# A change to a kernel

A Trainium2 kernel in raw Bass. Each change is traced through the code before it is run; then its result is given, and at the end why.

## The inputs

From the reference program:

~~~python
D_MODEL = 1024
BATCH = 1
SEQ = 256
DEPTH = 2
HEAD_DIM = 64
N_HEADS_MOBA = 4
N_HEADS_FOX = 4
N_HEADS_MLA = 4
N_HEADS_DIL = 4
W_MOBA = N_HEADS_MOBA * HEAD_DIM
W_FOX = N_HEADS_FOX * HEAD_DIM
W_DIL = N_HEADS_DIL * HEAD_DIM
MOBA_BLOCK = 256
MOBA_TOPK = 3
MOBA_Q_CHUNK = 64
Q_BLOCK = 128
MLA_Q_RANK = 192
MLA_KV_RANK = 128
MLA_NOPE_DIM = 64
MLA_ROPE_DIM = 32
MLA_V_DIM = 64
MLA_Q_UP = N_HEADS_MLA * (MLA_NOPE_DIM + MLA_ROPE_DIM)
MLA_KV_UP = N_HEADS_MLA * (MLA_NOPE_DIM + MLA_V_DIM)
W_MLA = N_HEADS_MLA * MLA_V_DIM
DILATED_CONFIGS = ((128, 1), (512, 4), (2048, 16))
ROPE_THETA = 10000.0
RMS_EPS = 1e-6
D_FF = -(-8 * D_MODEL // (3 * 256)) * 256
IN_SIZES = (3 * W_MOBA, 3 * W_FOX, N_HEADS_FOX, MLA_Q_RANK, MLA_KV_RANK, MLA_ROPE_DIM, 3 * W_DIL)
D_IN = 3 * W_MOBA + 3 * W_FOX + N_HEADS_FOX + MLA_Q_RANK + MLA_KV_RANK + MLA_ROPE_DIM + 3 * W_DIL
MIX_WIDTH = W_MOBA + W_FOX + W_MLA + W_DIL
CHUNK = 64
D_FF_2 = 2816
CONV_W = D_MODEL
CONV_K = 3
def setup_inputs(seed=0):
    out = dict(first_inputs(seed))
    for name, value in second_inputs(seed + 1).items():
        if name != "x":
            out[name + "_2"] = value
    return out
def setup_inputs(seed=0):
    import zlib
    import numpy as np
    out = dict(_drawn_inputs(seed))
    spreads = {}
    factors = {'g_mla_q': 8.0,
     'g_mla_kv': 5.022,
     'ffn1_post_2': 3.288,
     'b_gate_2': 26.604,
     'b_pool_group_2': 8.0,
     'pool_scale_2': 2.949,
     'ffn2_pre_2': 2.682,
     'ffn2_post_2': 3.986}
    for name, (base, spread) in spreads.items():
        noise = np.random.default_rng([zlib.crc32(name.encode()), seed]).standard_normal(out[name].shape)
        drawn = base * np.exp(spread * noise) if base else spread * noise
        out[name] = __import__('jax').numpy.asarray(drawn.astype(out[name].dtype))
    for name, factor in factors.items():
        out[name] = (out[name] * factor).astype(out[name].dtype)
    return out
~~~

## The kernel

This version passes the check below. Parts that the changes do not touch are left out, as marked.

~~~python
from contextlib import ExitStack
import numpy as np
import concourse.bass as bass
from concourse import mybir
F32 = mybir.dt.float32
F32R = mybir.dt.float32r
BF16 = mybir.dt.bfloat16
I32 = mybir.dt.int32
ALU = mybir.AluOpType
ACT = mybir.ActivationFunctionType
AX_X = mybir.AxisListType.X
P = 128
S = 256
# ... lines 14 to 17 left out
NJ = DFF // FC
LAYERS = 2
H = 4
HD = 64
# ... lines 22 to 26 left out
NEG = 1.0e30
ROPE_THETA = 10000.0
# ... lines 29 to 33 left out
W, R = 4, 3
UNIT = 2048
LAT0, MQ0, MV, DQ0, UPS, DV, FQ0, FV = 0, 2, 4, 5, 7, 8, 9, 11
# ... lines 37 to 75 left out
M0, M1, D0, D1, L0, F0, L1, F1 = range(8)
# ... lines 77 to 79 left out
def build(nc, A, out):
    with ExitStack() as ctx:
        def sb(name, shape, dt=F32):
            return ctx.enter_context(nc.sbuf_tensor(name, shape, dt))
        def sem(name):
            return ctx.enter_context(nc.semaphore(name))
        def two(name):
            return [sem(f"{name}{t}") for t in range(2)]
        Dp = ctx.enter_context(nc.psum_tensor("Dp", [P, 2048], F32))
        Gp = ctx.enter_context(nc.psum_tensor("Gp", [P, 1024], F32))
        Tp = ctx.enter_context(nc.psum_tensor("Tp", [P, 1024], F32))
# ... lines 91 to 94 left out
        def T(b, n=512, p=P):
            return Tp[0:p, b * 512:b * 512 + n]
# ... lines 97 to 116 left out
        ident = sb("ident", [P, P])
        prm = sb("prm", [P, 160])
        st = sb("st", [P, 81])
        sm = sb("sm", [P, 4, 32])
        causal = sb("causal", [P, S])
        dilm = sb("dilm", [P, S])
        dilc = sb("dilc", [P, S])
        upper = sb("upper", [P, 2, P])
        band = sb("band", [P, 4, 384])
        posi = sb("posi", [P, 2], I32)
        cosh = sb("cosh", [P, 2, 32])
        sinh = sb("sinh", [P, 2, 32])
        cosr = sb("cosr", [P, 2, 16])
        sinr = sb("sinr", [P, 2, 16])
        Z = sb("Z", [P, 10968])
        half = st[:, 0:2]
# ... lines 133 to 171 left out
        freq = Z[:, 2248:2280]
        red = Z[:, 2304:2368].rearrange("p (t d) -> p t d", t=2)
        cred = Z[:, 2368:2432].rearrange("p (t d) -> p t d", t=2)
        ang = Z[:, 2432:2496].rearrange("p (t d) -> p t d", t=2)
        trn = Z[:, 2496:2560].rearrange("p (t d) -> p t d", t=2)
        posf = Z[:, 2560:2562]
        rows_a, rows_b = Z[:, 2600:2728], Z[0:32, 2728:2856]
        dist = Z[:, 3000:3256].bitcast(I32)
        back = Z[:, 4296:4552].bitcast(I32)
        low = Z[:, 3256:3512].bitcast(I32)
        ok = Z[:, 3512:3768]
# ... lines 183 to 192 left out
        bgate = Z[:, 8192:10240]
        loaded = [sem(f"loaded{i}") for i in range(R)]
# ... lines 195 to 204 stand in the diff
        x_out = sem("x_out")
        y_c0, ysq, ygd = two("y_c0"), two("ysq"), two("ygd")
        ysum, yrs, xr = two("ysum"), two("yrs"), two("xr")
        xt, gn, ahi, alo = two("xt"), two("gn"), two("ahi"), two("alo")
        xsq, xsum, xrs = two("xsq"), two("xsum"), two("xrs")
        silu, fm, tf, fhi, flo = two("silu"), two("fm"), two("tf"), two("fhi"), two("flo")
        lat_out, pfree, kvo = two("lat_out"), two("pfree"), two("kvo")
# ... lines 212 to 216 left out
        fg_dve, fg_act, fg_sum, cum_put = sem("fg_dve"), sem("fg_act"), sem("fg_sum"), sem("cum_put")
        qk_t, q_out, k_out = sem("qk_t"), sem("q_out"), sem("k_out")
        s_done, masked, maxed, neg_max = sem("s_done"), sem("masked"), sem("maxed"), sem("neg_max")
        p_ready, dil_p, dil_s, recd = sem("p_ready"), sem("dil_p"), sem("dil_s"), sem("recd")
        p_turned, pT_act, pT_dve = sem("p_turned"), sem("pT_act"), sem("pT_dve")
        o_done, o_norm, o_turned, o_hi, o_lo = (sem("o_done"), sem("o_norm"), sem("o_turned"), sem("o_hi"),
                                                sem("o_lo"))
        z_act, z_dve, sig = two("z_act"), two("z_dve"), two("sig")
        pooled, d_hi, d_lo = sem("pooled"), sem("d_hi"), sem("d_lo")
        yp_f, yp_hi, yp_lo = sem("yp_f"), sem("yp_hi"), sem("yp_lo")
        u_turned, u_out, tap0, taps = sem("u_turned"), sem("u_out"), sem("tap0"), sem("taps")
        b_turned, conv, cv_hi, cv_lo = sem("b_turned"), sem("conv"), sem("cv_hi"), sem("cv_lo")
# ... lines 229 to 288 left out
        def o_turn_bank(n):
            if n == L0:
                return T(1, 256)
            return G(1, 256) if n == F1 else T(0, 256)
# ... lines 293 to 295 left out
            return sum(1 + ITEM[m][1] for m in range(n))
        block = ctx.enter_context(nc.Block())
# ... lines 298 to 311 stand in the diff
                r = raw[g % R][:, 0:4 * n].rearrange("p (k n) -> p k n", k=4)
                put(g, [(r[:, 2 * e:2 * e + 2, :], w[l, :, 4 * h + 2 * e:4 * h + 2 * e + 2, c0:c0 + n])
                        for e in range(2)])
            def all_rows(g, w, l, c0):
                r = raw[g % R][:, :].rearrange("p (k n) -> p k n", k=NK)
# ... lines 317 to 381 left out
            for t in range(2):
                for c in range(2):
                    sp.wait_ge(xr[t], 2 * STAGES - 1 + c)
                    sp.dma_start(ov[:, t, 512 * c:512 * c + 512], x[:, t, 512 * c:512 * c + 512]).then_inc(x_out, 16)
# ... lines 386 to 396 stand in the diff
                pool.wait_ge(xsum[t], s + 1)
                pool.tensor_tensor(rsx[:, t:t + 1], tx[:, t:t + 1], half[:, 0:1], ALU.pow).then_inc(xrs[t], 1)
            def y_rstd(t, s):
                eps = EPS * (4.0 if s in HALVED else 1.0)
                pool.wait_ge(ysq[t], 2 * s + 1)
                pool.tensor_scalar(ssy[:, 2 * t:2 * t + 1], ssy[:, 2 * t:2 * t + 1], eps, None, ALU.add
# ... lines 403 to 408 left out
                pool.tensor_tensor(rsy[:, t:t + 1], sy[:, t:t + 1], half[:, 0:1], ALU.pow).then_inc(yrs[t], 1)
            def lat_rstd(t, l):
                pool.wait_ge(lsq[t], 2 * l + 2)
                pool.tensor_scalar(ssm[:, 2 * t:2 * t + 2], ssm[:, 2 * t:2 * t + 2], EPS, None, ALU.add
                                   ).then_inc(lsum[t], 1)
                pool.wait_ge(lsum[t], l + 1)
                pool.tensor_tensor(rsm[:, 2 * t:2 * t + 2], ssm[:, 2 * t:2 * t + 2], half, ALU.pow
                                   ).then_inc(lrs[t], 1)
            def augment(t, l):
                pool.memset(zf[t][:, 0, :, HD + 1:HD + 2], 1.0)
# ... lines 419 to 438 stand in the diff
                for dst, n in ((gmla[:, 0:QR], "g_mla_q"), (gmla[:, QR:QR + KVR], "g_mla_kv"),
                               (bfor[:, :], "b_forget")):
                    pool.dma_start(dst, A[n][l].partition_broadcast(P)).then_inc(gmla_in, 16)
                lat_rstd(0, l)
                x_rstd(1, s)
                pool.dma_start(gp[0][:, :], A["g_post_mix"][l].partition_broadcast(P)).then_inc(gains_in[0], 16)
                pool.dma_start(gp[1][:, :], A["g_post_ffn"][l].partition_broadcast(P)).then_inc(gains_in[0], 16)
# ... lines 446 to 455 left out
                if l == 0:
                    pool.iota(bback, pattern=[[1, S]], base=0, channel_multiplier=-1).then_inc(iotas, 1)
                    pool.iota(bcount, pattern=[[1, S]], base=1, channel_multiplier=0).then_inc(iotas, 1)
                for t in range(2):
                    y_rstd(t, s)
            for l in range(LAYERS):
# ... lines 462 to 464 left out
                for j, n in enumerate(("ffn1_post_2", "mix_post_2", "ffn2_post_2")):
                    pool.dma_start(gp[j][:, :], A[n][l].partition_broadcast(P)).then_inc(gains_in[1], 16)
# ... lines 467 to 471 left out
                pool.dma_start(bgate, A["b_gate_2"][l].partition_broadcast(P)).then_inc(bgate_in, 16)
# ... lines 473 to 480 left out
        def _(act):
            act.dma_start(rows_a[0:16, :], A["g_pre_mix"].rearrange("l (k p) -> (l k) p", p=P)).then_inc(first_par, 16)
            act.dma_start(posi[:, :], A["positions"].rearrange("a (t p) -> p (a t)", p=P),
                          allow_slow_non_contiguous=True).then_inc(pos_loaded, 16)
            def cast(g, c0, n, rows=P):
# ... lines 486 to 492 stand in the diff
                    if l:
                        act.wait_ge(pg_done, 4 * l[0] + 4)
# ... lines 495 to 499 left out
                elif g == base1(l[0]) + UPS:
                    cast(g, 0, 512)
# ... lines 502 to 507 stand in the diff
                elif g == base1(l[0]) + UPS:
                    cast(g, 512, 768, QRH)
                else:
                    cast(g, 2 * LAT, 2 * LAT)
            def refill(freed):
                g = freed + W
                if g <= LAST:
                    hi_a(g)
                    hi_b(g)
# ... lines 517 to 526 left out
                                     ).then_inc(ysq[t], 1)
            def turned_hi(t, c, s):
                act.wait_ge(gn[t], 2 * s + c + 1)
# ... lines 530 to 536 stand in the diff
                                     accum_out=ssx[:, t:t + 1]).then_inc(xsq[t], 1)
            def boundary(s, last, after_squares, after_refill, first_eviction):
                square_y(0, 0, s, last)
# ... lines 540 to 585 left out
                    ffn_step(1, F, k - 2, g0)
                    refill(g0 + k - 2)
# ... lines 588 to 604 stand in the diff
            def latents(t, l):
                act.wait_ge(xrs[t], s_mix1(l) + 1)
                act.wait_ge(done[t], used(base1(l) + LAT0 + 1))
                nc.scalar.activation(ZL(t), D(t, 1, LAT), ACT.Copy, scale=rsx[:, t:t + 1]).then_inc(lat_out[t], 1)
                act.wait_ge(lat_out[t], l + 1)
                for j, (c0, n) in enumerate(((H, QR), (H + QR, KVR))):
                    nc.scalar.activation(lat_junk[:, 2 * t + j, 0:n], ZL(t, c0, n), ACT.Square, scale=float(n) ** -0.5,
                                         accum_out=ssm[:, 2 * t + j:2 * t + j + 1]).then_inc(lsq[t], 1)
            def latents_hi(t, l):
                act.wait_ge(lt[t], l + 1)
                nc.scalar.activation(b_hi[0:QRH, 5:7, tile(t)], T(1, 256, QRH).rearrange("p (k s) -> p k s", k=2),
                                     ACT.Copy).then_inc(lhi[t], 1)
                nc.scalar.activation(b_hi[:, 7, tile(t)], T(1)[:, 256:384], ACT.Copy).then_inc(lhi[t], 1)
            def ups(t, l):
# ... lines 619 to 621 left out
                nc.scalar.activation(vm[:, t, :, :], kv[:, :, 1, :], ACT.Copy).then_inc(kvo[t], 1)
                nc.scalar.activation(zq[:, t, :, :], D(t, 0, 384).rearrange("p (h d) -> p h d", h=H), ACT.Copy
                                     ).then_inc(pfree[t], 1)
            def values_moba(t, l):
                mix1_eviction(t, 2, l, ZM(t, 512, 256), D(t, 0, 256))
# ... lines 627 to 632 left out
            def q_turned(n, l):
                dq = pick(n)[0]
                act.wait_ge(qk_t, 16 * l + 2 * n + 1)
                nc.scalar.activation(qT[0:dq], T(0, 512, dq).rearrange("p (h s) -> p h s", h=H), ACT.Copy
                                     ).then_inc(q_out, 1)
# ... lines 638 to 644 left out
            def p_out(n, l):
# ... lines 646 to 651 left out
                nc.scalar.activation(pT[0], src.rearrange("p (h s) -> p h s", h=H), ACT.Copy).then_inc(pT_act, 1)
            def heads_hi(n, l):
# ... lines 654 to 656 left out
                nc.scalar.activation(b_hi[:, c:c + 2, tile(t)], o_turn_bank(n).rearrange("p (k s) -> p k s", k=2),
                                     ACT.Copy).then_inc(o_hi, 1)
# ... lines 659 to 669 stand in the diff
                nc.scalar.activation(fg[3], fg[4], ACT.Ln).then_inc(fg_act, 1)
                refill(b + 2)
                softmax(M0, l)
                latents_hi(1, l)
                refill(b + 3)
                p_out(M0, l)
# ... lines 676 to 726 left out
            def mix2_eviction(t, q, i, l, dst):
# ... lines 728 to 731 left out
                nc.scalar.activation(dst, D(t, q % 2), ACT.Copy, scale=rsx[:, t:t + 1]).then_inc(z_act[t], 1)
            def mixing2(l):
# ... lines 734 to 744 left out
                def u_copy(i):
                    act.wait_ge(u_turned, 4 * l + i + 1)
                    t, c = divmod(i, 2)
                    nc.scalar.activation(quad(cols_of(ZE), c, t), by4(quarter_bank(i)), ACT.Copy).then_inc(u_out, 1)
# ... lines 749 to 757 left out
                def gated_hi(t, c):
                    act.wait_ge(gt[t], 2 * l + c + 1)
                    nc.scalar.activation(quad(b_hi, c, t), by4(turn_bank(t, c)), ACT.Copy).then_inc(ghi[t], 1)
# ... lines 761 to 801 left out
                for k in range(NK):
                    nc.scalar.activation(cols_of(ZA)[:, k, :], cols_of(ZE)[:, k, :], ACT.Copy,
                                         scale=prm[:, 80 + 24 * l + 16 + k:80 + 24 * l + 17 + k]).then_inc(tap0, 1)
# ... lines 805 to 830 left out
                gated_hi(1, 1)
                refill(b + 33)
# ... lines 833 to 850 stand in the diff
                g0 = b + FFN1
                boundary(s, g0 - 1, *hooks, lambda: ffn_step(0, f_1(l), 1, g0))
                swiglu(f_1(l), g0)
                if l + 1 < LAYERS:
                    end_of_ffn(s_ffn1(l), f_1(l), g0, lambda: latents(0, l + 1))
# ... lines 856 to 866 left out
        def _(dve):
# ... lines 868 to 872 left out
            def lo(g, e):
                dve.wait_ge(hi_done, 2 * g + e + 1)
                if any(g == base1(l) + UPS for l in range(LAYERS)):
                    if e == 0:
                        low_part(g, 0, 512)
                    else:
                        low_part(g, 512, 768, QRH)
                elif any(g in (base1(l), base1(l) + 1) for l in range(LAYERS)):
                    low_part(g, 2 * LAT * e, 2 * LAT)
                else:
                    low_part(g, 1024 * e, 1024)
            def refill(freed):
                for e in range(2):
                    if freed + W <= LAST:
                        lo(freed + W, e)
# ... lines 888 to 914 left out
            def gained(t, c, s):
                dve.wait_ge(xt[t], 2 * s + c + 1)
                if t == 1:
                    dve.wait_ge(alo[0], 2 * s + c + 1)
                elif s:
                    dve.wait_ge(alo[1], 2 * s - 1 + c)
                g0 = gain_col(s) + 4 * c
                V.tensor_tensor(by4(stage[:, c, :]), by4(turn_bank(t, c)),
                                prm[:, g0:g0 + 4].unsqueeze(2).broadcast_to([P, 4, P]), ALU.mult).then_inc(gn[t], 1)
            def turned_lo(t, c, s):
                dve.wait_ge(ahi[t], 2 * s + c + 1)
                V.tensor_tensor(quad(a_lo, c, t), by4(stage[:, c, :]), quad(a_hi, c, t).bitcast(F32), ALU.subtract
                                ).then_inc(alo[t], 1)
# ... lines 928 to 982 left out
            def nothing():
                pass
# ... lines 985 to 1034 stand in the diff
                for j, dil in enumerate((4, 16)):
                    V.tensor_scalar(low, dist, dil - 1, None, ALU.bitwise_and).then_inc(mask_step, 1)
                    dve.wait_ge(mask_step, 3 + 3 * j)
                    V.tensor_scalar(dilm[:, :], low, 0.0, None, ALU.is_equal).then_inc(mask_step, 1)
                    dve.wait_ge(mask_step, 4 + 3 * j)
                    V.tensor_tensor(dilc[:, :], dilc[:, :], dilm[:, :], ALU.add).then_inc(mask_step, 1)
                    dve.wait_ge(mask_step, 5 + 3 * j)
# ... lines 1042 to 1053 stand in the diff
                V.tensor_scalar(bw2[:, 0:P], bcount[:, 0:P], float(w), None, ALU.min).then_inc(band_step, 1)
                dve.wait_ge(band_step, n + 3)
# ... lines 1056 to 1060 left out
                V.tensor_scalar(band[:, g, S:384], bw1[:, 0:P], 1.0 / w, None, ALU.mult).then_inc(band_step, 1)
                dve.wait_ge(band_step, n + 7)
                V.tensor_tensor(band[:, g, 0:P], band[:, g, 0:P], ident[:, :], ALU.subtract).then_inc(band_step, 1)
# ... lines 1064 to 1066 left out
            def bands(k):
                if k == 5:
                    dve.wait_ge(iotas, 3)
                    V.tensor_scalar(bw0, bback, 0.0, None, ALU.is_ge).then_inc(band_step, 1)
# ... lines 1071 to 1079 left out
            def latent_key_rope(t, l):
                kr = ZL(t, H + QR + KVR, ROPE_D).rearrange("p (e d) -> p e d", e=2)
                if l == 0 and t == 0:
                    dve.wait_ge(tab_act, 4)
# ... lines 1084 to 1090 left out
                V.tensor_tensor(zk[:, t, :, HD:HD + 16], heads(kr_tmp[:, t, 0, 16:32]), heads(kr_tmp[:, t, 1, 0:16]),
                                ALU.subtract).then_inc(kr_rope[t], 1)
                V.tensor_tensor(zk[:, t, :, HD + 16:HD + 32], heads(kr_tmp[:, t, 1, 16:32]),
                                heads(kr_tmp[:, t, 0, 0:16]), ALU.add).then_inc(kr_rope[t], 1)
            def latent_query_rope(t, l):
# ... lines 1096 to 1105 left out
                V.tensor_tensor(q[:, :, 0, :], q[:, :, 0, :], w[:, :, 1, :], ALU.subtract).then_inc(q_rope[t], 1)
                V.tensor_tensor(q[:, :, 1, :], q[:, :, 1, :], w[:, :, 0, :], ALU.add).then_inc(q_rope[t], 1)
            def latents_lo(t, l):
                dve.wait_ge(lhi[t], 2 * l + 2)
                V.tensor_tensor(b_lo[0:QRH, 5:7, tile(t)], T(1, 256, QRH).rearrange("p (k s) -> p k s", k=2),
                                b_hi[0:QRH, 5:7, tile(t)].bitcast(F32), ALU.subtract).then_inc(llo[t], 1)
                V.tensor_tensor(b_lo[:, 7, tile(t)], T(1)[:, 256:384], b_hi[:, 7, tile(t)].bitcast(F32), ALU.subtract
                                ).then_inc(llo[t], 1)
            def rotate(t, l, unit, i, dst, turned):
# ... lines 1115 to 1128 left out
                V.tensor_tensor(v[:, :, 0, :], v[:, :, 0, :], w[:, :, 1, :], ALU.subtract).then_inc(turned, 1)
                V.tensor_tensor(v[:, :, 1, :], v[:, :, 1, :], w[:, :, 0, :], ALU.add).then_inc(turned, 1)
            def rotate_moba(t, l):
                rotate(t, l, MQ0 + 1, 1, ZM(t, 0, 512), rope_m[t])
# ... lines 1133 to 1144 left out
            def forget_b(l):
                dve.wait_ge(fg_act, 2 * l + 1)
                V.tensor_scalar(fg[4], fg[2], 1.0, None, ALU.add).then_inc(fg_dve, 1)
            def forget_c(l):
# ... lines 1149 to 1151 left out
                V.tensor_tensor(fg[0], fg[1], fg[3], ALU.subtract).then_inc(fg_dve, 1)
            def forget_sums(l):
                dve.wait_ge(fg_sum, l + 1)
                cum = T(0, 8).rearrange("p (t h) -> p t h", t=2)
                V.tensor_scalar(cumq, cum, HD ** 0.5, None, ALU.mult).then_inc(cum_put, 1)
                V.tensor_scalar(cumk, cum, -HD ** 0.5, None, ALU.mult).then_inc(cum_put, 1)
            def k_turned(n, l):
# ... lines 1159 to 1161 left out
                V.tensor_copy(kT[0:dq, :, tile(t)], T(1, 512, dq).rearrange("p (h s) -> p h s", h=H)
                              ).then_inc(k_out, 1)
            def mask(n, l):
                _, scale, m, _ = pick(n)
# ... lines 1166 to 1171 stand in the diff
                V.scalar_tensor_tensor(out=probs[t], in0=score_view(n), scalar=scale,
                                       in1=m[:, S - nk:S].unsqueeze(1).broadcast_to([P, H, nk]),
                                       op0=ALU.mult, op1=ALU.add).then_inc(masked, 1)
# ... lines 1175 to 1186 left out
            def dil_sums(n, l):
                dve.wait_ge(dil_p, 2 * l + ITEM[n][1] + 1)
                V.tensor_reduce(sums(n), probs[ITEM[n][1]], AX_X, ALU.add).then_inc(dil_s, 1)
# ... lines 1190 to 1197 left out
            def normalise(n, l):
# ... lines 1199 to 1202 left out
                V.tensor_tensor(o_buf(n).rearrange("p (h d) -> p h d", h=H),
                                value_bank(n).rearrange("p (h d) -> p h d", h=H),
                                rec(n).unsqueeze(2).broadcast_to([P, H, HD]), ALU.mult).then_inc(o_norm, 1)
            def heads_lo(n, l):
# ... lines 1207 to 1209 left out
                V.tensor_tensor(b_lo[:, c:c + 2, tile(t)], o_turn_bank(n).rearrange("p (k s) -> p k s", k=2),
                                b_hi[:, c:c + 2, tile(t)].bitcast(F32), ALU.subtract).then_inc(o_lo, 1)
            def mixing1(l):
# ... lines 1213 to 1221 stand in the diff
                forget_b(l)
                latents_norm(1, l)
                latent_key_rope(1, l)
                mask(M0, l)
                maxima(M0, l)
# ... lines 1227 to 1312 left out
            def gate_eviction(t, i, l):
# ... lines 1314 to 1318 left out
                V.scalar_tensor_tensor(out=rows_of(ZB if i < 2 else ZE, t, i % 2), in0=D(t, i % 2),
                                       scalar=rsx[:, t:t + 1], in1=bgate[:, 512 * i:512 * i + 512],
                                       op0=ALU.mult, op1=ALU.add).then_inc(z_dve[t], 1)
            def d_low(g, l):
                dve.wait_ge(d_hi, 4 * l + g + 1)
                V.tensor_tensor(b_lo[:, 2 * g:2 * g + 2, :], quarter_bank(g).rearrange("p (k s) -> p k s", k=2),
                                b_hi[:, 2 * g:2 * g + 2, :].bitcast(F32), ALU.subtract).then_inc(d_lo, 1)
# ... lines 1326 to 1335 left out
            def pool_low(g, l):
                dve.wait_ge(yp_hi, 4 * l + g + 1)
                V.tensor_tensor(b_lo[:, 2 * g:2 * g + 2, :], stage[:, g % 2, :].rearrange("p (k s) -> p k s", k=2),
                                b_hi[:, 2 * g:2 * g + 2, :].bitcast(F32), ALU.subtract).then_inc(yp_lo, 1)
            def conv_tap(s, ks, l):
# ... lines 1341 to 1344 left out
                for k in ks:
                    tap = 80 + 24 * l + 8 * (2 - s) + k
                    V.scalar_tensor_tensor(out=dst[:, k, s:S], in0=src[:, k, 0:S - s], scalar=prm[:, tap:tap + 1],
                                           in1=dst[:, k, s:S], op0=ALU.mult, op1=ALU.add).then_inc(taps, 1)
# ... lines 1349 to 1354 left out
            def conv_low(c, l):
                dve.wait_ge(cv_hi, 2 * l + c + 1)
                V.tensor_tensor(a_lo[:, 4 * c:4 * c + 4, :], cols_of(ZA)[:, 4 * c:4 * c + 4, :],
                                a_hi[:, 4 * c:4 * c + 4, :].bitcast(F32), ALU.subtract).then_inc(cv_lo, 1)
# ... lines 1359 to 1363 left out
            def conv_gated(t, c, l):
# ... lines 1365 to 1369 left out
                V.tensor_tensor(v, v, rows_of(ZE, t, c), ALU.add).then_inc(gated[t], 1)
# ... lines 1371 to 1374 left out
            def mixing2(l):
# ... lines 1376 to 1443 left out
                conv_gated(1, 1, l)
                refill(b + 32)
# ... lines 1446 to 1456 stand in the diff
                boundary(s, g0 - 1, *hooks, lambda: mult(0, f_1(l), 0))
                swiglu(f_1(l), g0, bands if l == 0 else None)
# ... lines 1459 to 1471 left out
        def _(pe):
            mm = nc.tensor.matmul
            def three(o, hi, lo, wh, wl, start, stop):
                mm(o, hi, wh, start=start, stop=False, skip_group_check=True)
                mm(o, hi, wl, start=False, stop=False, skip_group_check=True)
                return mm(o, lo, wh, start=False, stop=stop, skip_group_check=True)
            def split_ready(t, g, e):
                if t == 0:
# ... lines 1480 to 1486 stand in the diff
                    ins = nc.tensor.transpose(turn_bank(t, c)[:, P * k:P * k + P],
                                              x[:, t, 512 * c + P * k:512 * c + P * k + P], ident[:, :])
                ins.then_inc(xt[t], 1)
            def turn_x_both(t, s):
                turn_x(t, s, 0)
                turn_x(t, s, 1)
# ... lines 1493 to 1512 left out
            def swiglu(s, F, g0, end_of_0):
# ... lines 1514 to 1524 left out
                def down(t, j, middle=None):
                    g = g0 + dn_unit(j)
                    hi, lo = f_buf(j, t)
# ... lines 1528 to 1537 left out
                def last_down(t):
                    g = g0 + dn_unit(NJ - 1)
                    hi, lo = f_buf(NJ - 1, t)
# ... lines 1541 to 1577 left out
            def mixing1(l):
                s, b = s_mix1(l), base1(l)
                def latent_half(t, h, middle=None):
                    turned_x_ready(t, s, h)
                    half_rows(t, b + LAT0 + h, h, D(t, 1, LAT), LAT, a_hi, a_lo, middle)
                def chunk(t, u, h, i):
                    if h == 0 and i > 1:
                        pe.wait_ge(pfree[t], 7 * l + i - 1)
                    half_rows(t, b + u + h, h, D(t, 0), 512, a_hi, a_lo)
                def values_chunk(t, u, i):
                    pe.wait_ge(pfree[t], 7 * l + i - 1)
                    all_rows(t, b + u, D(t, 0, 256))
                def ups(t):
# ... lines 1591 to 1598 left out
                    if t == 0:
                        pe.wait_ge(masked, 8 * l + M0 + 1)
                    else:
                        pe.wait_ge(o_norm, 8 * l + D0 + 1)
                    ins = three(D(t, 1), b_hi[:, 7, tile(t)], b_lo[:, 7, tile(t)], whi[g % W][:, 0:512],
                                wlo[g % W][:, 0:512], True, True)
                    ins.then_inc(done[t], 1)
                def turn_latents(t):
                    pe.wait_ge(lnorm[t], 2 * l + 2)
                    for k in range(2):
                        nc.tensor.transpose(T(1, 512, QRH)[:, P * k:P * k + P], ZL(t, H + QRH * k, QRH), ident[:, :])
# ... lines 1610 to 1615 stand in the diff
                def turn_qk(n):
                    kind, t = ITEM[n]
                    dq = pick(n)[0]
                    for e, of in ((0, q_of), (1, k_of)):
                        for h in range(H):
                            ins = nc.tensor.transpose(T(e, 512, dq)[:, P * h:P * h + P], of(kind, t, h), ident[:, :])
# ... lines 1622 to 1658 left out
                def out_part(t, u, n, first, last, middle=None):
# ... lines 1660 to 1672 left out
                            if middle is not None:
                                middle()
# ... lines 1675 to 1700 stand in the diff
                turn_latents(1)
                chunk(1, MQ0, 1, 1)
                pe.wait_ge(cum_put, 2 * l + 2)
                turn_p(M0)
                chunk(0, DQ0, 1, 3)
                values(M0)
# ... lines 1707 to 1714 left out
                pe.wait_ge(o_lo, 8 * l + M0 + 1)
# ... lines 1716 to 1795 left out
            def mixing2(l):
# ... lines 1797 to 1926 left out
                step(1, 35, lambda: turn_x_both(0, s + 1))
                step(1, 36)
            pe.wait_ge(con, 2)
# ... lines 1930 to 1937 stand in the diff
            for l in range(LAYERS):
                swiglu(s_f21(l), f_21(l), base2(l), next_turn(s_f21(l)))
                mixing2(l)
                swiglu(s_f22(l), f_22(l), mixer2(l) + 37, next_turn(s_f22(l)))
_INS = ["x", "positions", "w_in", "b_forget", "g_mla_q", "w_mla_q_up", "g_mla_kv", "w_mla_kv_up", "w_out",
        "g_pre_mix", "g_post_mix", "w_gate", "w_up", "w_down", "g_pre_ffn", "g_post_ffn", "ffn1_pre_2",
# ... lines 1944 to 1959 left out
~~~

## The check

Each version is built for the chip and then run in the instruction-level simulator with its race detector on. The run must end, and the outputs must be finite and agree with the reference within bounds. A version can fail by a data race, a semaphore race, a deadlock, NaN or inf, wrong values, a read of memory that it has not written, or a refusal by the build. The simulator fills memory that was never written with NaN and refuses most reads of bytes that still belong to an earlier tile. The race detector takes semaphore waits and drains, with what follows from them, as order. Queue order serves between TensorE's matmuls and transposes, except in the row-tile case below; on another engine it does not order a compute instruction's write after an earlier compute instruction's read, whatever the distance. It also counts as data races, when nothing orders them, two engines on one PSUM bank and 32-partition quadrant, reads included; two matmuls from different row tiles of one tiling mode into one bank and quadrant; and two Pool instructions in which different Q7 cores both read or both write the same 16 partitions, the cores being counted from each operand's start partition. A wait on an engine's compute instruction covers its earlier compute instructions. Most reads of SBUF or PSUM bytes last written under another tensor's name are refused, padding included.

## Change 1, to the kernel above

~~~diff
--- before.py
+++ after.py
@@ -195,10 +195,12 @@
         hi_done, split_done = sem("hi_done"), sem("split_done")
         done = two("done")
         pg_done = sem("pg_done")
-        x_loaded = two("x_loaded")
+        x_loaded = [two(f"x_loaded{t}") for t in range(2)]
+        first_loaded = sem("first_loaded")
         first_par, par_loaded, pos_loaded = sem("first_par"), sem("par_loaded"), sem("pos_loaded")
         con, par_turned, par_ready = sem("con"), sem("par_turned"), sem("par_ready")
         tab, tab_act = sem("tab"), sem("tab_act")
+        tri = sem("tri")
         iotas, mask_step, band_step = sem("iotas"), sem("mask_step"), sem("band_step")
         gains_in = [sem("gains_in1"), sem("gains_in2")]
         gmla_in, bgate_in = sem("gmla_in"), sem("bgate_in")
@@ -298,14 +300,22 @@
         @block.sync
         def _(sp):
             xin = A["x"].rearrange("a (t p) d -> p (a t) d", p=P)
-            sp.dma_start(x[:, 0, :], xin[:, 0, :]).then_inc(x_loaded[0], 16)
+            def x_half(t, c):
+                cs = slice(512 * c, 512 * c + 512)
+                sp.dma_start(x[:, t, cs], xin[:, t, cs]).then_inc(x_loaded[t][c], 16)
+            x_half(0, 0)
             def put(g, parts):
                 if g >= R:
                     sp.wait_ge(split_done, 2 * (g - R) + 2)
+                if g == 0:
+                    sp.dma_start(*parts[0]).then_inc(first_loaded, 16)
+                    sp.dma_start(*parts[1]).then_inc(loaded[0], 16)
+                    x_half(1, 0)
+                    x_half(0, 1)
+                    x_half(1, 1)
+                    return
                 for dst, src in parts:
                     sp.dma_start(dst, src).then_inc(loaded[g % R], 16)
-                if g == 0:
-                    sp.dma_start(x[:, 1, :], xin[:, 1, :]).then_inc(x_loaded[1], 16)
             def rows(w):
                 return w.rearrange("l (k p) n -> l p k n", p=P)
             def half_rows(g, w, l, h, c0, n):
@@ -386,11 +396,60 @@
             sp.wait_ge(x_out, 64)
         @block.gpsimd
         def _(pool):
+            pool.iota(dist, pattern=[[-1, S]], base=P, channel_multiplier=1).then_inc(iotas, 1)
             pool.memset(ident[:, :], 0.0).then_inc(con, 1)
             pool.wait_ge(con, 1)
             pool.affine_select(out=ident[:, :], in_=ident[:, :], compare_op=ALU.not_equal, fill=1.0,
                                base=0, pattern=[[-1, P]], channel_multiplier=1).then_inc(con, 1)
             pool.memset(half[:, 0:2], -0.5).then_inc(con, 1)
+            f = np.float32(ROPE_THETA) ** (-np.arange(0, HD, 2, dtype=np.float32) / np.float32(HD))
+            for j in range(32):
+                ins = pool.memset(freq[:, j:j + 1], float(f[j]))
+            ins.then_inc(con, 1)
+            pool.wait_ge(pos_loaded, 16)
+            pool.tensor_copy(posf, posi[:, :]).then_inc(tab, 1)
+            pool.wait_ge(con, 4)
+            pool.wait_ge(tab, 1)
+            pool.tensor_tensor(ang, freq.unsqueeze(1).broadcast_to([P, 2, 32]),
+                               posf.unsqueeze(2).broadcast_to([P, 2, 32]), ALU.mult).then_inc(tab, 1)
+            pool.wait_ge(tab, 2)
+            magic = 1.5 * 2.0 ** 23
+            pool.tensor_scalar(trn, ang, 1.0 / (2 * np.pi), magic, ALU.mult, ALU.add).then_inc(tab, 1)
+            pool.wait_ge(tab, 3)
+            pool.tensor_scalar(trn, trn, magic, None, ALU.subtract).then_inc(tab, 1)
+            c1 = 6.28125
+            c2 = float(np.float32(int((2 * np.pi - c1) * 2 ** 20) / 2 ** 20))
+            c3 = 2 * np.pi - c1 - c2
+            for j, cc in enumerate((c1, c2, c3)):
+                pool.wait_ge(tab, 4 + 2 * j)
+                pool.tensor_scalar(red, trn, -cc, None, ALU.mult).then_inc(tab, 1)
+                pool.wait_ge(tab, 5 + 2 * j)
+                pool.tensor_tensor(ang, ang, red, ALU.add).then_inc(tab, 1)
+            pool.wait_ge(tab, 10)
+            lim = float(np.nextafter(np.float32(np.pi), np.float32(0)))
+            pool.tensor_scalar(red, ang, lim, -lim, ALU.min, ALU.max).then_inc(tab, 1)
+            pool.wait_ge(tab, 11)
+            pool.tensor_scalar(cred, red, 0.0, 2.0, ALU.min, ALU.mult).then_inc(tab, 1)
+            pool.wait_ge(tab, 12)
+            pool.tensor_tensor(cred, cred, red, ALU.subtract).then_inc(tab, 1)
+            pool.wait_ge(tab, 13)
+            pool.tensor_scalar(cred, cred, float(np.pi / 2), None, ALU.add).then_inc(tab, 1)
+            pool.memset(causal[:, :], 0.0).then_inc(tri, 1)
+            pool.memset(upper[:, :, :], 1.0).then_inc(tri, 1)
+            pool.wait_ge(tri, 2)
+            pool.affine_select(out=causal[:, :], in_=causal[:, :], compare_op=ALU.is_ge, fill=-NEG,
+                               base=P, pattern=[[-1, S]], channel_multiplier=1).then_inc(tri, 1)
+            pool.affine_select(out=upper[:, 0, :], in_=upper[:, 0, :], compare_op=ALU.is_ge, fill=0.0,
+                               base=0, pattern=[[1, P]], channel_multiplier=-1).then_inc(tri, 1)
+            for j, n in enumerate(("ffn1_pre_2", "g_pre_ffn", "mix_pre_2", "ffn2_pre_2")):
+                pool.dma_start(rows_a[16 * j + 16:16 * j + 32, :],
+                               A[n].rearrange("l (k p) -> (l k) p", p=P)).then_inc(par_loaded, 16)
+            pool.dma_start(rows_a[80:128, :], A["conv_w_2"].rearrange("l c (k p) -> (l c k) p", p=P)
+                           ).then_inc(par_loaded, 16)
+            pool.dma_start(rows_b[0:16, :], A["b_pool_group_2"].rearrange("l g (k p) -> (l g k) p", p=P)
+                           ).then_inc(par_loaded, 16)
+            pool.dma_start(rows_b[16:32, :], A["pool_scale_2"].rearrange("l (k p) -> (l k) p", p=P)
+                           ).then_inc(par_loaded, 16)
             def x_rstd(t, s):
                 pool.wait_ge(xsq[t], s + 1)
                 pool.tensor_scalar(tx[:, t:t + 1], ssx[:, t:t + 1], EPS, None, ALU.add).then_inc(xsum[t], 1)
@@ -419,20 +478,6 @@
                 pool.memset(zf[t][:, 1, :, HD:HD + 1], 1.0)
                 pool.tensor_copy(zf[t][:, 0, :, HD:HD + 1], cumq[:, t, :].unsqueeze(2))
                 pool.tensor_copy(zf[t][:, 1, :, HD + 1:HD + 2], cumk[:, t, :].unsqueeze(2)).then_inc(aug[t], 1)
-            for j, n in enumerate(("ffn1_pre_2", "g_pre_ffn", "mix_pre_2", "ffn2_pre_2")):
-                pool.dma_start(rows_a[16 * j + 16:16 * j + 32, :],
-                               A[n].rearrange("l (k p) -> (l k) p", p=P)).then_inc(par_loaded, 16)
-            pool.dma_start(rows_a[80:128, :], A["conv_w_2"].rearrange("l c (k p) -> (l c k) p", p=P)
-                           ).then_inc(par_loaded, 16)
-            pool.dma_start(rows_b[0:16, :], A["b_pool_group_2"].rearrange("l g (k p) -> (l g k) p", p=P)
-                           ).then_inc(par_loaded, 16)
-            pool.dma_start(rows_b[16:32, :], A["pool_scale_2"].rearrange("l (k p) -> (l k) p", p=P)
-                           ).then_inc(par_loaded, 16)
-            f = np.float32(ROPE_THETA) ** (-np.arange(0, HD, 2, dtype=np.float32) / np.float32(HD))
-            for j in range(32):
-                ins = pool.memset(freq[:, j:j + 1], float(f[j]))
-            ins.then_inc(con, 1)
-            pool.iota(dist, pattern=[[-1, S]], base=P, channel_multiplier=1).then_inc(iotas, 1)
             for l in range(LAYERS):
                 s = s_mix1(l)
                 x_rstd(0, s)
@@ -486,7 +531,10 @@
                 return nc.scalar.activation(whi[g % W][0:rows, c0:c0 + n], raw[g % R][0:rows, c0:c0 + n], ACT.Copy
                                             ).then_inc(hi_done, 1)
             def hi_a(g):
-                act.wait_ge(loaded[g % R], 32 * (g // R + 1))
+                if g == 0:
+                    act.wait_ge(first_loaded, 16)
+                else:
+                    act.wait_ge(loaded[g % R], 32 * (g // R + 1) - (16 if g % R == 0 else 0))
                 if g >= W:
                     freed = g - W
                     l = [l for l in range(LAYERS) if mixer2(l) + PG == freed]
@@ -502,6 +550,8 @@
                 else:
                     cast(g, 0, 2 * LAT)
             def hi_b(g):
+                if g == 0:
+                    act.wait_ge(loaded[0], 16)
                 l = [l for l in range(LAYERS) if g in (base1(l) + LAT0, base1(l) + LAT0 + 1, base1(l) + UPS)]
                 if not l:
                     cast(g, 1024, 1024)
@@ -530,7 +580,8 @@
                 nc.scalar.activation(quad(a_hi, c, t), by4(stage[:, c, :]), ACT.Copy).then_inc(ahi[t], 1)
             def square_x(t, s):
                 if s == 0:
-                    act.wait_ge(x_loaded[t], 16)
+                    for c in range(2):
+                        act.wait_ge(x_loaded[t][c], 16)
                 else:
                     act.wait_ge(xr[t], 2 * s)
                 nc.scalar.activation(xjunk[:, DM * t:DM * t + DM], x[:, t, :], ACT.Square, scale=1.0 / 32,
@@ -588,17 +639,30 @@
             def end_of_ffn(s, F, g0, first_eviction):
                 boundary(s, g0 + NFFN - 1, lambda: ffn_step(1, F, NFFN - 3, g0),
                          lambda: ffn_step(1, F, NFFN - 2, g0), first_eviction)
+            act.wait_ge(con, 3)
+            nc.scalar.activation(st[:, 80:81], half[:, 0:1], ACT.Sin)
             hi_a(0)
             turned_hi(0, 0, 0)
             hi_b(0)
+            turned_hi(1, 0, 0)
             turned_hi(0, 1, 0)
             hi_a(1)
             hi_b(1)
-            turned_hi(1, 0, 0)
             turned_hi(1, 1, 0)
             square_x(0, 0)
+            square_x(1, 0)
             hi_a(2)
             hi_b(2)
+            def rotary_tables():
+                act.wait_ge(tab, 14)
+                nc.scalar.activation(sinh[:, :, :], red, ACT.Sin).then_inc(tab_act, 1)
+                nc.scalar.activation(cosh[:, :, :], cred, ACT.Sin).then_inc(tab_act, 1)
+                act.wait_ge(tab_act, 2)
+                even = "p t (d e) -> p t d e"
+                nc.scalar.activation(sinr[:, :, :], sinh[:, :, :].rearrange(even, e=2)[:, :, :, 0], ACT.Copy
+                                     ).then_inc(tab_act, 1)
+                nc.scalar.activation(cosr[:, :, :], cosh[:, :, :].rearrange(even, e=2)[:, :, :, 0], ACT.Copy
+                                     ).then_inc(tab_act, 1)
             def mix1_eviction(t, i, l, dst, src):
                 act.wait_ge(done[t], used(base1(l) + (1, 3, 4, 6, 7, 8, 10, 11)[i]))
                 nc.scalar.activation(dst, src, ACT.Copy, scale=rsx[:, t:t + 1]).then_inc(pfree[t], 1)
@@ -659,11 +723,16 @@
             def mixing1(l):
                 b = base1(l)
                 refill(b + 0)
-                latents(1, l)
+                if l:
+                    latents(1, l)
                 latents_hi(0, l)
                 refill(b + 1)
-                values_moba(0, l)
-                q_turned(M0, l)
+                if l:
+                    values_moba(0, l)
+                    q_turned(M0, l)
+                else:
+                    q_turned(M0, l)
+                    values_moba(0, l)
                 act.wait_ge(fg_dve, 5 * l + 2)
                 nc.scalar.activation(fg[2], fg[1], ACT.Exp, scale=-1.0).then_inc(fg_act, 1)
                 act.wait_ge(fg_dve, 5 * l + 3)
@@ -833,18 +902,10 @@
             def nothing():
                 pass
             latents(0, 0)
-            square_x(1, 0)
             hi_a(3)
             hi_b(3)
-            act.wait_ge(tab, 10)
-            nc.scalar.activation(sinh[:, :, :], red, ACT.Sin).then_inc(tab_act, 1)
-            nc.scalar.activation(cosh[:, :, :], cred, ACT.Sin).then_inc(tab_act, 1)
-            act.wait_ge(tab_act, 2)
-            even = "p t (d e) -> p t d e"
-            nc.scalar.activation(sinr[:, :, :], sinh[:, :, :].rearrange(even, e=2)[:, :, :, 0], ACT.Copy
-                                 ).then_inc(tab_act, 1)
-            nc.scalar.activation(cosr[:, :, :], cosh[:, :, :].rearrange(even, e=2)[:, :, :, 0], ACT.Copy
-                                 ).then_inc(tab_act, 1)
+            rotary_tables()
+            latents(1, 0)
             for l in range(LAYERS):
                 s, b = s_mix1(l), base1(l)
                 hooks = mixing1(l)
@@ -985,50 +1046,7 @@
             def end_of_ffn(s, F, g0, first_eviction):
                 boundary(s, g0 + NFFN - 1, nothing, lambda: ffn_step(1, F, NFFN - 3),
                          lambda: ffn_step(1, F, NFFN - 2), first_eviction)
-            dve.wait_ge(par_turned, 1)
-            V.tensor_copy(prm[:, 0:16], T(1, 16)).then_inc(par_ready, 1)
-            dve.wait_ge(par_ready, 1)
-            gained(0, 0, 0)
-            gained(0, 1, 0)
-            lo(0, 0)
-            turned_lo(0, 0, 0)
-            turned_lo(0, 1, 0)
-            lo(0, 1)
-            gained(1, 0, 0)
-            gained(1, 1, 0)
-            lo(1, 0)
-            lo(1, 1)
-            turned_lo(1, 0, 0)
-            turned_lo(1, 1, 0)
-            lo(2, 0)
-            lo(2, 1)
-            dve.wait_ge(pos_loaded, 16)
-            dve.wait_ge(con, 4)
-            V.tensor_copy(posf, posi[:, :]).then_inc(tab, 1)
-            dve.wait_ge(tab, 1)
-            V.tensor_tensor(ang, freq.unsqueeze(1).broadcast_to([P, 2, 32]),
-                            posf.unsqueeze(2).broadcast_to([P, 2, 32]), ALU.mult).then_inc(tab, 1)
-            dve.wait_ge(tab, 2)
-            magic = 1.5 * 2.0 ** 23
-            V.tensor_scalar(trn, ang, 1.0 / (2 * np.pi), magic, ALU.mult, ALU.add).then_inc(tab, 1)
-            dve.wait_ge(tab, 3)
-            V.tensor_scalar(trn, trn, magic, None, ALU.subtract).then_inc(tab, 1)
-            c1 = 6.28125
-            c2 = float(np.float32(int((2 * np.pi - c1) * 2 ** 20) / 2 ** 20))
-            c3 = 2 * np.pi - c1 - c2
-            for j, cc in enumerate((c1, c2, c3)):
-                dve.wait_ge(tab, 4 + j)
-                V.scalar_tensor_tensor(out=ang, in0=trn, scalar=-cc, in1=ang, op0=ALU.mult, op1=ALU.add
-                                       ).then_inc(tab, 1)
-            dve.wait_ge(tab, 7)
-            lim = float(np.nextafter(np.float32(np.pi), np.float32(0)))
-            V.tensor_scalar(red, ang, lim, -lim, ALU.min, ALU.max).then_inc(tab, 1)
-            dve.wait_ge(tab, 8)
-            V.scalar_tensor_tensor(out=cred, in0=red, scalar=-1.0, in1=red, op0=ALU.mult, op1=ALU.max
-                                   ).then_inc(tab, 1)
-            dve.wait_ge(tab, 9)
-            V.tensor_scalar(cred, cred, -1.0, float(np.pi / 2), ALU.mult, ALU.add).then_inc(tab, 1)
-            def masks():
+            def dilated_masks():
                 dve.wait_ge(iotas, 1)
                 V.tensor_scalar(ok, dist, 0.0, None, ALU.is_ge).then_inc(mask_step, 1)
                 V.tensor_scalar(dilc[:, :], dist, float(P), None, ALU.is_le).then_inc(mask_step, 1)
@@ -1042,12 +1060,27 @@
                 V.tensor_tensor(dilc[:, :], dilc[:, :], ok, ALU.mult).then_inc(mask_step, 1)
                 dve.wait_ge(mask_step, 9)
                 V.tensor_scalar(dilm[:, :], dilc[:, :], 1.0, -1.0, ALU.min, ALU.add).then_inc(mask_step, 1)
-                V.tensor_scalar(causal[:, :], ok, NEG, -NEG, ALU.mult, ALU.add).then_inc(mask_step, 1)
+                dve.wait_ge(mask_step, 10)
+                V.tensor_scalar(dilm[:, :], dilm[:, :], NEG, None, ALU.mult).then_inc(mask_step, 1)
                 dve.wait_ge(mask_step, 11)
-                V.tensor_scalar(dilm[:, :], dilm[:, :], NEG, None, ALU.mult).then_inc(mask_step, 1)
-                V.memset(upper[:, 1, :], 1.0).then_inc(mask_step, 1)
-                V.tensor_scalar(upper[:, 0, :], dist[:, P:S], 0.0, None, ALU.is_le).then_inc(mask_step, 1)
-                dve.wait_ge(mask_step, 14)
+            dilated_masks()
+            dve.wait_ge(par_turned, 1)
+            V.tensor_copy(prm[:, 0:16], T(1, 16)).then_inc(par_ready, 1)
+            dve.wait_ge(par_ready, 1)
+            gained(0, 0, 0)
+            lo(0, 0)
+            turned_lo(0, 0, 0)
+            lo(0, 1)
+            gained(1, 0, 0)
+            gained(0, 1, 0)
+            turned_lo(1, 0, 0)
+            turned_lo(0, 1, 0)
+            gained(1, 1, 0)
+            lo(1, 0)
+            lo(1, 1)
+            turned_lo(1, 1, 0)
+            lo(2, 0)
+            lo(2, 1)
             def pooling_band(g):
                 w, n = WINDOWS[g], 8 * g
                 V.tensor_scalar(bw1, bback, float(w), None, ALU.is_lt).then_inc(band_step, 1)
@@ -1166,6 +1199,8 @@
                 t = ITEM[n][1]
                 nk = P * (t + 1)
                 dve.wait_ge(s_done, 8 * l + n + 1)
+                if l == 0 and n == M0:
+                    dve.wait_ge(tri, 4)
                 earlier = [i for i in range(n) if ITEM[i][1] == t]
                 if earlier:
                     dve.wait_ge(p_turned, 12 * l + turned_before(earlier[-1] + 1))
@@ -1213,9 +1248,15 @@
                 b = base1(l)
                 latents_norm(0, l)
                 latent_key_rope(0, l)
-                refill(b + 0)
-                rotate_moba(0, l)
-                latents_lo(0, l)
+                if l:
+                    refill(b + 0)
+                    rotate_moba(0, l)
+                    latents_lo(0, l)
+                else:
+                    lo(b + W, 0)
+                    rotate_moba(0, l)
+                    latents_lo(0, l)
+                    lo(b + W, 1)
                 forget_a(l)
                 refill(b + 1)
                 k_turned(M0, l)
@@ -1446,11 +1487,10 @@
                 gated_lo(1, 0, l)
                 gated_lo(1, 1, l)
                 refill(b + 33)
+            lo(3, 0)
+            lo(3, 1)
             dve.wait_ge(par_turned, 2)
             V.tensor_copy(prm[:, 16:160], T(0)[:, 16:160]).then_inc(par_ready, 1)
-            lo(3, 0)
-            lo(3, 1)
-            masks()
             for l in range(LAYERS):
                 s, g0 = s_mix1(l), base1(l) + FFN1
                 hooks = mixing1(l)
@@ -1480,7 +1520,7 @@
                     pe.wait_ge(split_done, 2 * g + e + 1)
             def turn_x(t, s, c):
                 if s == 0:
-                    pe.wait_ge(x_loaded[t], 16)
+                    pe.wait_ge(x_loaded[t][c], 16)
                 else:
                     pe.wait_ge(xr[t], 2 * s - 1 + c)
                 for k in range(4):
@@ -1610,6 +1650,8 @@
                     nc.tensor.transpose(T(1)[:, 256:384], ZL(t, H + QR, KVR), ident[:, :]).then_inc(lt[t], 1)
                 def forget_sums():
                     pe.wait_ge(fg_dve, 5 * l + 5)
+                    if l == 0:
+                        pe.wait_ge(tri, 4)
                     mm(T(0)[:, 0:4], upper[:, 0, :], fg[0][:, 0, :], start=True, stop=True)
                     mm(T(0)[:, 4:8], upper[:, 1, :], fg[0][:, 0, :], start=True, stop=False)
                     mm(T(0)[:, 4:8], upper[:, 0, :], fg[0][:, 1, :], start=False, stop=True).then_inc(fg_sum, 1)
@@ -1675,26 +1717,35 @@
                     ins.then_inc(done[t], 1)
                 latent_half(0, 0)
                 if l == 0:
-                    turn_x_both(1, s)
+                    turn_x(0, 0, 1)
+                    turn_x(1, 0, 1)
+                    latent_half(1, 0)
                     latent_half(0, 1)
+                    latent_half(1, 1)
+                    chunk(0, MQ0, 0, 1)
+                    pe.wait_ge(par_loaded, 7 * 16)
+                    nc.tensor.transpose(T(0, 128), rows_a, ident[:, :])
+                    nc.tensor.transpose(T(0)[:, 128:160], rows_b, ident[0:32, 0:32]).then_inc(par_turned, 1)
+                    chunk(0, MQ0, 1, 1)
+                    turn_latents(0)
+                    chunk(1, MQ0, 0, 1)
+                    pe.wait_ge(par_ready, 2)
                 else:
                     latent_half(0, 1)
                     turn_x_both(1, s)
-                chunk(0, MQ0, 0, 1)
-                if l == 0:
-                    pe.wait_ge(par_loaded, 7 * 16)
-                    nc.tensor.transpose(T(0, 128), rows_a, ident[:, :])
-                    nc.tensor.transpose(T(0)[:, 128:160], rows_b, ident[0:32, 0:32]).then_inc(par_turned, 1)
-                latent_half(1, 0)
-                chunk(0, MQ0, 1, 1)
-                latent_half(1, 1)
-                turn_latents(0)
-                values_chunk(0, MV, 2)
+                    chunk(0, MQ0, 0, 1)
+                    latent_half(1, 0)
+                    chunk(0, MQ0, 1, 1)
+                    latent_half(1, 1)
+                    turn_latents(0)
+                    values_chunk(0, MV, 2)
                 pe.wait_ge(rope_m[0], 3 * l + 3)
                 pe.wait_ge(llo[0], 2 * l + 2)
-                pe.wait_ge(par_ready, 2)
                 turn_qk(M0)
-                chunk(1, MQ0, 0, 1)
+                if l == 0:
+                    values_chunk(0, MV, 2)
+                else:
+                    chunk(1, MQ0, 0, 1)
                 scores(M0)
                 chunk(0, DQ0, 0, 3)
                 forget_sums()
@@ -1930,8 +1981,8 @@
             pe.wait_ge(first_par, 16)
             nc.tensor.transpose(T(1, 16), rows_a[0:16, :], ident[0:16, 0:16]).then_inc(par_turned, 1)
             turn_x(0, 0, 0)
-            turn_x(0, 0, 1)
             pe.wait_ge(par_ready, 1)
+            turn_x(1, 0, 0)
             for l in range(LAYERS):
                 mixing1(l)
                 swiglu(s_ffn1(l), f_1(l), base1(l) + FFN1, next_turn(s_ffn1(l)))
~~~

### Trace

1. Hunks in order.
- Semaphores: `x_loaded` becomes a 2x2 list; `first_loaded` and `tri` are new.
- SP: x arrives in four [P, 512] halves; unit 0's parts signal `first_loaded` and `loaded[0]`.
- Pool: `dist` iota first; the rotary angle chain moves here from DVE (14 `tab` steps); `causal` and `upper` are built here under `tri`; parameter DMAs follow.
- ACT: new waits in `hi_a`, `hi_b`, `square_x`; a Sin into `st[:, 80:81]`; reordered `turned_hi`; `square_x(1, 0)` and `latents(1, 0)` earlier; `rotary_tables`; `q_turned` before `values_moba` in layer 0.
- DVE: rotary code removed, `dilated_masks` first, reordered `gained`/`turned_lo`/`lo`, `tri` wait in `mask`, split refill in `mixing1(0)`.
- PE: x turns by half, interleaved latent halves, parameter transposes later, `values_chunk(0, MV, 2)` after `turn_qk(M0)`.

2. Weight loads. Do the new `loaded` thresholds count correctly? Unit 0 gives `loaded[0]` 16 and `first_loaded` 16. Unit 3 adds 32: total 48, and the wait is 32*2 - 16 = 48. Unit 6: 96 - 16 = 80. Units with g % 3 != 0 keep 32 per trip. `half_rows` makes two parts, so `parts[1]` exists; part 0 covers columns 0 to 2*LAT and `hi_a(0)` casts exactly `cast(g, 0, 2 * LAT)`; `hi_b(0)` takes the rest. Could unit 3's DMA satisfy `loaded[0] >= 16`? `put(3)` waits `split_done` 2, which needs `lo(0, 1)`, which waits `hi_done` 2, after `hi_b(0)` passed. Closed.

3. x halves. Each semaphore has one DMA of 16; `turn_x` waits the half it reads, and `square_x` both halves. The names come out as `x_loaded00` to `x_loaded11`, all distinct.

4. Pool constants. `con` goes ident 1, select 2, half 3, freq 4. The Trainium skill (GPSIMD engine page) says consecutive Pool instructions do not synchronise the Q7 cores, but all these operands start at partition 0, so each core meets its own rows, and waits stand between steps anyway. ACT's Sin waits `con` 3 and reads `half`, written by then. `st` has 81 columns, so column 80 is in bounds; its other users, if any, are in left-out lines.

5. The `tab` chain: posf 1, ang 2, trn 3, trn 4. Loop j=0: wait 4, red 5, wait 5, ang 6; j=1: 7, 8; j=2: 9, 10. Clamp: wait 10, gives 11; cred 12, 13, 14. ACT waits 14. Each rewrite of `red` follows a wait on the add that read it (6, 8, 10). Values: min(red, 0)*2 - red is red for negative red and -red otherwise, so -|red|; adding pi/2 gives the old result. The products with c1 and c2 are short enough that splitting the fused step costs nothing visible. No tab wait is left on DVE; `latent_key_rope(0, 0)` waits `tab_act` 4, which `rotary_tables` still raises four times.

6. Triangles. `causal`: keep 0 where P + p - j >= 0, else -NEG; the old form was dist >= 0 with the same dist. `upper[:, 0]`: keep 1 where j - p >= 0; the old test was p - j <= 0. The sense of `affine_select` agrees with the ident build (keep where not_equal, else fill). `tri` ends at 4. The readers are `mask(M0)` on DVE, first of the items, and `forget_sums` on PE; both wait `tri` 4.

7. `mask_step`: ok 1, dilc 2, the loop 3 to 8, mult 9, dilm 10, wait 10, dilm 11, wait 11. The removed causal and upper increments go with the removed wait at 14. `dist` is the first `iotas` increment, so `iotas` 1 means dist.

8. Start-up cycle? DVE: `gained(0,0)`, `lo(0,0)`, `turned_lo(0,0)`, `lo(0,1)`, `gained(1,0)`, `gained(0,1)`. ACT: `hi_a(0)`, `turned_hi(0,0)`, `hi_b(0)`, `turned_hi(1,0)`, `turned_hi(0,1)`. `gained(1,0)` needs `xt[1]` 1, which PE gives right after `par_ready` 1, and `alo[0]` 1. `gained(0,1)` needs `xt[0]` 2, behind `latent_half(0, 0)`, whose needs (`lo(0,*)`, `turned_lo(0,0)`) are already issued. `gained(1,1)` needs `alo[0]` 2, from `turned_lo(0,1)` just before. `lo(1,*)` needs `hi(1)`, which ACT issues before `turned_hi(1,1)`. No cycle. The `stage` halves are rewritten only after `alo[0]`, which follows `ahi[0]`, so ACT's read is covered.

9. PSUM of `turn_bank`. Its definition is left out. Could `turn_x(1, 0, 0)` overwrite a bank that `gained(0, 0)` still reads? The new code has no wait for that read, so it needs bank (1,0) to differ from (0,0). The printed order only suggests this: the turn stands after `par_ready` 1, which frees T(1). If t=1 uses T, the later `T(0)` parameter transposes follow `latent_half(1, 1)`, which needs both t=1 halves split, so the reads are over. This rests partly on unseen lines.

10. PE shared waits. `split_ready` waits only for t == 0: `latent_half(1, 0)` follows (0, 0), (1, 1) follows (0, 1), and `chunk(1, MQ0, 0, 1)` follows t=0's. The `done[t]` order per t stays units 0, 1, 2, 3, 4. D(0,1) and D(1,1) are different banks, so interleaved accumulation is safe.

11. Are `rows_a`/`rows_b` overwritten before the later transposes? Of PE's work, `latents(1, 0)` waits only `latent_half(1, 1)`, now ahead of them, and writes ZL(1). ZL's definition is left out. LAT is 4+192+128+32 = 356; two of these plus two 768-wide ZM blocks make 2248, exactly where `freq` starts. That fits ZL and ZM lying below the rows at 2600. DVE writes in `mixing1` follow its `par_turned` 2 wait.

12. Mid-chain waits. ACT: `latents(0,0)`, `hi(3)`, rotary, `latents(1,0)`. `latents(1,0)` needs `xrs[1]`; Pool does it after `lat_rstd(0)`, which needs `lsq[0]` from `latents(0,0)`, already issued. `chunk(0, MQ0, 1, 1)` needs `lo(3)`, now ahead of DVE's `par_turned` 2 wait, so that pair cannot lock; `par_turned` 2 needs only `lo(2)`. `turn_latents(0)` needs `latents_norm(0)`, after the prm copy. T(0) is rewritten by `turn_qk` only after `par_ready` 2.

13. Layer 0's MV. `values_chunk(0, MV, 2)` needs `pfree[0]` 1 (rotate) and unit 4's split; DVE runs `lo(4,0)`, rotate, `latents_lo`, `lo(4,1)`, with `hi(4)` and `latents_hi(0)` earlier on ACT. `q_turned(M0)` needs `turn_qk`, issued before that chunk. Does `q_out` no longer covering `values_moba` expose `values(M0)`? `chunk(0, DQ0, 0, 3)` waits `pfree[0]` 2, which includes that eviction, and precedes it. Closed.

14. Weighing. Counts, values and orders close. The riskiest new access is `turn_x(1, 0, 0)` into its bank ahead of `latent_half(0, 0)`; `pe.wait_ge(par_ready, 1)` closes it if t=1 turns into T. Left-out definitions of `turn_bank` and ZL are the residual risk. The forecast is that the version passes.

Verdict before the run: it passes the check (chance of passing: 85 in 100).

### Result

The version passed the check. It also gave the right result on a Trainium2 chip.

## Why change 1 passed

A near version failed with a data race:

~~~text
PsumBankConflict: PSUM bank conflict (core 0): PE WRITE(Tp) and the earlier DVE READ(Tp) both use PSUM bank 6, partitions 0-31, and nothing orders them: the earlier instruction is DVE instruction #13 and engine PE is only synchronized with DVE instructions through #12.
Prior Instruction I-3778 : DVE TensorTensor wait:S[xt0]>=1 out=[dt.float32@stage_set:[[1024, 128], [1, 512]]] in=[dt.float32@Tp_set:[[1024, 128], [1, 512]], dt.float32@prm_set:[[160, 128], [1, 4], [0, 128]]] op=AluOpType.mult  update:S[gn0]++1
[cut]
~~~

From that version to this one:

~~~diff
--- before.py
+++ after.py
@@ -1651,6 +1651,6 @@
                 def forget_sums():
                     pe.wait_ge(fg_dve, 5 * l + 5)
-                if l == 0:
-                    pe.wait_ge(tri, 4)
+                    if l == 0:
+                        pe.wait_ge(tri, 4)
                     mm(T(0)[:, 0:4], upper[:, 0, :], fg[0][:, 0, :], start=True, stop=True)
                     mm(T(0)[:, 4:8], upper[:, 1, :], fg[0][:, 0, :], start=True, stop=False)
~~~

The easiest place to break is the PE write of the forget sums into T(0). The bank rule is in the check's description and the message: PE writing a bank that DVE reads, unordered, is a race. The PSUM page of the Trainium skill makes it a real collision when the two are in the same bank and quadrant at the same time.

In the near version `if l == 0:` stood at the level of `def forget_sums():`. That ended the function after `pe.wait_ge(fg_dve, 5 * l + 5)`. The three `mm` lines then ran at once when mixing1(0) was traced, behind `tri` 4 only.

Dp fills four banks and Gp two, so T(0) is bank 6. DVE #13 is `gained(0, 0, 0)`: 11 mask instructions, the `prm` copy as #12, then this read with `xt0` and `gn0`. PE knew DVE only through #12, from `pe.wait_ge(par_ready, 1)`. The cut message does not print the PE write; the first `mm` into T(0) is likely.

Here the `tri` wait and the products stay inside `forget_sums`, called after `scores(M0)`. `pe.wait_ge(fg_dve, 5 * l + 5)` waits for a DVE instruction later than #13, which covers that read.

The trace in hindsight. The forecast was right. No single step decided it: step 6 found the `tri` 4 wait in `forget_sums`, and steps 8 to 13 closed the reordered start. No step traced T(0) under `forget_sums` or its `fg_dve` wait, the place where the near version broke.

Steps 9 and 11 rested on the left-out `turn_bank` and ZL, and step 13 partly on left-out `pfree` increments. The pass settles those doubts for the checker. The message adds that chunk (0, 0) turns into bank 6, T(0), and that `par_ready` 1 does not cover its read. The pass thus means `turn_x(1, 0, 0)` does not write that bank unordered; T(1) is likely.

To carry over. When a change adds a guarded wait inside a nested Python helper, check by indentation that the instructions after it stay in the helper and behind its first wait, and that this wait or another ahead of them covers the last reader of the PSUM bank they write.
